# A change to a kernel

A Trainium2 kernel in Tile for eight cores. Each change is traced through the code before it is run; then its result is given, and at the end why.

## The inputs

From the reference program:

~~~python
D_MODEL = 1024
BATCH = 1
SEQ = 1024
DEPTH = 1
D_SSM = D_MODEL
SSM_GROUP = 16
N_SSM_GROUPS = D_SSM // SSM_GROUP
SSM_STATE = 64
DT_MIN = 1e-3
DT_MAX = 1e-1
D_CONV = D_MODEL
CONV_WIDTH = 31
D_FF = ((8 * D_MODEL // 3 + 127) // 128) * 128
FFN_RESIDUAL_SCALE = 0.5
D_IN_PROJ = D_SSM + 2 * D_CONV + 2 * D_MODEL
RMS_EPS = 1e-6
LN_EPS = 1e-5
kernel_name = "macaron_s5_conformer_gated_hybrid"
~~~

The reference program's inputs, by name, type and shape, before any split over the cores:

~~~text
x: bfloat16 [1, 1024, 1024]
norm_ffn1_g: bfloat16 [1, 1024]
w_ffn1_up: bfloat16 [1, 1024, 5632]
w_ffn1_down: bfloat16 [1, 2816, 1024]
norm_mix_g: bfloat16 [1, 1024]
w_in: bfloat16 [1, 1024, 5120]
ssm_a_re: bfloat16 [1, 64, 64]
ssm_a_im: bfloat16 [1, 64, 64]
ssm_log_dt: bfloat16 [1, 64]
ssm_b_re: bfloat16 [1, 64, 64, 16]
ssm_b_im: bfloat16 [1, 64, 64, 16]
ssm_c_re: bfloat16 [1, 64, 16, 64]
ssm_c_im: bfloat16 [1, 64, 16, 64]
ssm_d: bfloat16 [1, 1024]
w_ssm_glu: bfloat16 [1, 1024, 2048]
conv_dw_w: bfloat16 [1, 31, 1, 1024]
conv_dw_b: bfloat16 [1, 1024]
conv_ln_g: bfloat16 [1, 1024]
conv_ln_b: bfloat16 [1, 1024]
w_conv_pw: bfloat16 [1, 1024, 1024]
w_out: bfloat16 [1, 1024, 1024]
norm_ffn2_g: bfloat16 [1, 1024]
w_ffn2_up: bfloat16 [1, 1024, 5632]
w_ffn2_down: bfloat16 [1, 2816, 1024]
norm_final_g: bfloat16 [1024]
~~~

## The kernel

This version passes the check below. Parts that the changes do not touch are left out, as marked.

~~~python
import math
from contextlib import ExitStack
from concourse import bass, mybir
from concourse.libnrt import (
    PhysicalAddress,
    get_dma_mask_from_physical,
    logical_to_physical_core_id,
)
from concourse.masks import make_identity
BF = mybir.dt.bfloat16
F32 = mybir.dt.float32
ACT = mybir.ActivationFunctionType
OP = mybir.AluOpType
ALL = ("core_a", "core_b", "hbm")
D = 1024
DFF = 2816
HALF = DFF // 2
RMS_EPS = 1e-6
LN_EPS = 1e-5
HALVES = (slice(0, 512), slice(512, 1024))
PIECES = (slice(0, 512), slice(512, 768), slice(768, 1024))
MAGIC = 12582912.0
TWO_PI = 6.283185
# ... lines 24 to 26 left out
def input_shard_spec():
# ... lines 28 to 41 left out
    }
def phys_of(arm, r):
    base = arm.logical - arm.logical % 8
    return logical_to_physical_core_id(base + r, arm.node_id_4 & 1, trn_type="TRN2")
def kernel(tc, ins, outs):
    nc = tc.nc
    with (
        tc.sbuf_pool(name="ring", bufs=9) as ring,
        tc.sbuf_pool(name="const", bufs=1) as cp,
        tc.sbuf_pool(name="tmp", bufs=2) as tp,
        tc.psum_pool(name="ps", bufs=8) as pp,
    ):
        def ps(dtype=F32, n=512):
            return pp.tile([128, n], dtype, name="ps", tag="ps")
        with tc.manual_schedule():
            body(tc, nc, ins, outs[0], ring, cp, tp, ps)
def body(tc, nc, ins, out, ring, cp, tp, ps):
    V, S, G, T = nc.vector, nc.scalar, nc.gpsimd, nc.tensor
    groups = [list(range(8))]
    recv = cp.tile([128, D], F32, name="recv")
    h_all = cp.tile([128, 8, 8, 128], BF, name="h_all")
    y_all = cp.tile([128, 8, 128], BF, name="y_all")
    z_all = cp.tile([128, 8, 128], BF, name="z_all")
    x1 = cp.tile([128, D], F32, name="x1")
    junk = cp.tile([128, D], BF, name="junk")
    pid = nc.sync.partition_id()
    half = pid % 2
    xt = cp.tile([128, 2, D], BF, name="xt")
    xr = ins["x"][0]
    nc.sync.dma_start(out=xt[:, 0, :], in_=xr[bass.ds(half * 128, 128), :])
    nc.sync.dma_start(out=xt[:, 1, :], in_=xr[bass.ds(128 - half * 128, 128), :])
    V.memset(junk[:, 0:512], 1.0)
    ident = cp.tile([128, 128], BF, name="ident")
    make_identity(nc, ident[:])
    ident2 = cp.tile([128, 128], BF, name="ident2")
    V.tensor_scalar(ident2[:], ident[:], 2.0, None, op0=OP.mult)
    def wtile():
        return ring.tile([128, 8 * 512], BF, name="w", tag="w")
    def cols(src2d, c0, n):
        return src2d[:, c0 if not isinstance(c0, int) else slice(c0, c0 + n)].rearrange("(k p) n -> p k n", p=128)
    def load_cols(src2d, c0, n):
        t = wtile()
        v = t[:, : 8 * n].rearrange("p (k n) -> p k n", k=8)
        nc.sync.dma_start(out=v, in_=cols(src2d, c0, n))
        return v
    def load_pair(src2d, c0, c1, n, nk):
        t = wtile()
        r = []
        for i, c in enumerate((c0, c1)):
            v = t[:, i * 8 * n : (i + 1) * 8 * n].rearrange("p (k n) -> p k n", k=8)
            for k in range(0, 8, 8 if i else nk):
                k1 = 8 if i else k + nk
                nc.sync.dma_start(out=v[:, k:k1], in_=cols(src2d[k * 128 : k1 * 128, :], c, n))
            r.append(v)
        return r
    def load_rows(src2d, k0, nk):
        t = wtile()
        v = t[:, : nk * D].rearrange("p (k n) -> p k n", k=nk)
        nc.sync.dma_start(out=v, in_=src2d[k0 * 128 : (k0 + nk) * 128, :].rearrange("(k p) n -> p k n", p=128))
        return v
    q = nc.gpsimd
    rows8 = lambda nm: ins[nm][0].rearrange("(k p) -> k p", p=128)
    g1r = cp.tile([8, 128], BF, name="g1r")
    q.dma_start(out=g1r[:], in_=rows8("norm_ffn1_g"))
    sin, ssm = {}, {}
    sin["ldt"] = cp.tile([128, 8], BF, name="ldt")
    q.dma_start(out=sin["ldt"][:], in_=ins["ssm_log_dt"][0].partition_broadcast(128))
    arow = sin["arow"] = cp.tile([8, 4, 64], BF, name="arow")
    for i, nm in enumerate(("ssm_a_re", "ssm_a_im")):
        q.dma_start(out=arow[:, 2 * i, :], in_=ins[nm][0])
    cw = cp.tile([32, 128], BF, name="cw")
    lnr = cp.tile([24, 128], BF, name="lnr")
    nc.scalar.dma_start(out=cw[0:31, :], in_=ins["conv_dw_w"][0, :, 0, :])
    nc.scalar.dma_start(out=cw[31:32, :], in_=ins["conv_dw_b"][:, :])
    for i, nm in enumerate(("conv_ln_g", "conv_ln_b", "norm_ffn2_g")):
        nc.scalar.dma_start(out=lnr[i * 8 : i * 8 + 8, :], in_=rows8(nm))
    mhalf = cp.tile([128, 1], F32, name="mhalf")
    V.memset(mhalf[:], -0.5)
    hpi = cp.tile([128, 1], F32, name="hpi")
    V.memset(hpi[:], math.pi / 2)
    onef = cp.tile([128, 128], F32, name="onef")
    V.memset(onef[:], 1.0)
    ones = cp.tile([128, 1], BF, name="ones")
    V.memset(ones[:], 1.0 / D)
    dummy = cp.tile([128, 1], F32, name="dummy")
    dummy2 = cp.tile([1, 64], F32, name="dummy2")
    dummy3 = cp.tile([1, 64], BF, name="dummy3")
    def transpose_rows(src, n, nm):
        p = ps(BF, 1024)
        T.transpose(p[:, :n], src, ident[:n, :n])
        t = cp.tile([128, n], F32, name=nm)
        V.tensor_copy(t[:], p[:, :n])
        return t
    def rstd_of(parts, name):
        acc = None
        for p in parts:
            t = tp.tile([128, 1], F32, name="ms")
            if acc is None:
                V.tensor_scalar(t[:], p, 1.0 / D, RMS_EPS, op0=OP.mult, op1=OP.add)
            else:
                V.scalar_tensor_tensor(out=t[:], in0=p, scalar=1.0 / D, in1=acc[:], op0=OP.mult, op1=OP.add)
            acc = t
        r = cp.tile([128, 1], F32, name=name)
        G.tensor_tensor(out=r[:], in0=acc[:], in1=mhalf[:], op=OP.pow)
        return r
    def residual_norm(x, base, scale, psums, gb, name, hout):
        xg = tp.tile([128, 512], F32, name="xg", tag="t2")
        acc = None
        for i, (p, sl) in enumerate(zip(psums, PIECES)):
            V.scalar_tensor_tensor(out=x[:, sl], in0=p[:, : sl.stop - sl.start], scalar=scale, in1=base[:, sl], op0=OP.mult, op1=OP.add)
            s1 = tp.tile([128, 1], F32, name="ss")
            S.activation(junk[:, sl], x[:, sl], ACT.Square, accum_out=s1[:])
            if i < 2:
                cs = slice(i * 512, i * 512 + 256)
                G.tensor_tensor(out=xg[:, i * 256 : (i + 1) * 256], in0=x[:, cs], in1=gb[:, cs], op=OP.mult)
            t = tp.tile([128, 1], F32, name="ms")
            if acc is None:
                V.tensor_scalar(t[:], s1[:], 1.0 / D, RMS_EPS, op0=OP.mult, op1=OP.add)
            else:
                V.scalar_tensor_tensor(out=t[:], in0=s1[:], scalar=1.0 / D, in1=acc[:], op0=OP.mult, op1=OP.add)
            acc = t
        r = cp.tile([128, 1], F32, name="rstd" + name)
        G.tensor_tensor(out=r[:], in0=acc[:], in1=mhalf[:], op=OP.pow)
        for c in range(4):
            cs = slice(c * 256, (c + 1) * 256)
            if c % 2:
                V.scalar_tensor_tensor(out=hout[:, cs], in0=x[:, cs], scalar=r[:], in1=gb[:, cs], op0=OP.mult, op1=OP.mult)
            else:
                S.activation(hout[:, cs], xg[:, c * 128 : c * 128 + 256], ACT.Copy, scale=r[:])
    def transposed(src, dst):
        for h in range(2):
            p = ps(BF, 1024)
            for k in range(4):
                T.transpose(p[:, k * 128 : (k + 1) * 128], src[:, (h * 4 + k) * 128 : (h * 4 + k + 1) * 128], ident[:])
            o = dst[:, h * 4 : h * 4 + 4, :].rearrange("p k t -> p (k t)")
            if h:
                V.tensor_copy(o, p[:, :512])
            else:
                S.copy(o, p[:, :512])
    def to_partner(cc, src, dst, sem):
        for arm in tc.SwitchCoreId([mybir.EngineType.Pool], n=128):
            pd = phys_of(arm, arm.logical % 8 ^ 1)
            pa_ = PhysicalAddress.from_phys(pd)
            assert get_dma_mask_from_physical(arm.pa.phys, pd) == 0xFFFF
            cc.remote_dma_fused([
                bass.RemoteDMATransfer(
                    dma_engine_mask=0xFFFF,
                    srcs=[src],
                    dsts=[bass.Dst(dst, rid=pa_.rid, pnc=pa_.pnc, write_sem=sem.sem)],
                )
            ])
    def rms_bcast(wp, dgr):
        p = ps()
        T.matmul(p[:, 0:256], lhsT=onef[:], rhs=dgr[:].rearrange("p a t -> p (a t)"), start=True, stop=True)
        rbc = wp.tile([128, 256], F32, name="rbc")
        V.tensor_copy(rbc[:], p[:, 0:256])
        return rbc
    def ffn_up(wu, hx, split, rms, late):
        steps = []
        for c0 in range(0, HALF, 256):
            n = min(256, HALF - c0)
            steps.append((c0, n, load_pair(wu, bass.ds(half * HALF + c0, n), bass.ds(half * HALF + (DFF + c0), n), n, 4 if c0 == 0 else 8)))
        def mms(ps2, step, toks):
            for p, wt in zip(ps2, step[2]):
                for tok in toks:
                    for i in range(step[1] // 128):
                        for k in range(8):
                            if tok is None:
                                o, r = p[:, i * 256 : (i + 1) * 256], hx[:, :, k, :]
                            else:
                                o, r = p[:, i * 256 + tok * 128 : i * 256 + (tok + 1) * 128], hx[:, tok, k, :]
                            T.matmul(o, lhsT=wt[:, k, i * 128 : (i + 1) * 128], rhs=r, start=k == 0, stop=k == 7)
        pending = []
        def finish_late():
            o, a, b = pending.pop(0)
            V.tensor_tensor(out=o, in0=a, in1=b, op=OP.mult)
        def finish(ps2, step):
            w = step[1] // 128
            m = w * 256
            rb = rbc[:].unsqueeze(1).to_broadcast([128, w, 256])
            tok = lambda a: a.rearrange("p (a t) -> p a t", a=w)
            gt = tp.tile([128, 512], F32, name="gt", tag="t1")
            sg = tp.tile([128, 512], F32, name="sg", tag="t0")
            sr = tp.tile([128, 512], F32, name="sr", tag="t2")
# ... lines 226 to 229 left out
            if pending:
                finish_late()
            pending.append((gT[:, a : a + w, :].rearrange("p a t -> p (a t)"), sr[:, :m], ps2[1][:, :m]))
            hook(step[0] // 256)
        first = [(ps(), ps()) for st in steps[: max(split, 1)]]
        def part(i, ks):
            for k in ks:
                for ps2, st in zip(first, steps):
                    for p, wt in zip(ps2, st[2]):
                        T.matmul(p[:, i * 256 : i * 256 + 128], lhsT=wt[:, k, i * 128 : (i + 1) * 128], rhs=hx[:, 0, k, :], start=k == 0, stop=k == 7)
        if split:
            part(0, range(4))
            yield
            part(0, range(4, 8))
            part(1, range(8))
            yield
            for ps2, st in zip(first, steps):
                mms(ps2, st, (1,))
        else:
            mms(first[0], steps[0], (0, 1))
        rbc = rms()
        gT, hook = late()
        for ps2, st in zip(first, steps):
            finish(ps2, st)
        for st in steps[len(first) :]:
            ps2 = (ps(), ps())
            mms(ps2, st, (None,))
            finish(ps2, st)
        finish_late()
        yield
    def ffn_down(gT, wd, tok, pieces):
        r = []
        for sl in pieces:
            p = ps()
            for k in range(11):
                T.matmul(p[:, : sl.stop - sl.start], lhsT=gT[:, k, tok * 128 : (tok + 1) * 128], rhs=wd[k // 4][:, k % 4, sl], start=k == 0, stop=k == 10)
            r.append(p)
        return r
    cc1 = tc.collective(replica_groups=groups, shared_outs=[recv[:], h_all[:], y_all[:], z_all[:]], sems=4)
    wbs = ExitStack()
    with cc1 as cc:
        sems = cc.sems
        with tc.sbuf_pool(name="wa", bufs=1, reuse_waits="tile") as wp:
            h1T = wp.tile([128, 2, 8, 128], BF, name="h1T")
            junk2 = wp.tile([128, D], BF, name="junk2", tag="sx")
            gen = ssm_constants(nc, sin, cp, wp, tp, ps, ident, hpi, ssm)
            next(gen)
            p = ps()
            for i in range(6):
                T.matmul(p[:], lhsT=junk[:, 0:128], rhs=junk[:, 0:512], start=True, stop=True)
            g1c = transpose_rows(g1r[:], 8, "g1c")
            cw4 = wp.tile([32, 4, 4, 32], BF, name="cw4")
            V.tensor_copy(cw4[:], cw[:].rearrange("k (b c) -> k b c", b=4).unsqueeze(2).to_broadcast([32, 4, 4, 32]))
            p = ps(BF, 1024)
            for b in range(4):
                T.transpose(p[:, b * 32 : (b + 1) * 32], cw4[:, b].rearrange("k r c -> k (r c)"), ident[:32, :32])
            pv = p[:, :128].rearrange("p (b k) -> p b k", b=4)
            wcol = wp.tile([128, 4, 36], BF, name="wcol")
# ... lines 288 to 291 left out
            cb4 = cp.tile([128, 4], F32, name="cb4")
# ... lines 293 to 307 left out
            for i in range(2):
                ss = tp.tile([128, 1], F32, name="ss")
# ... lines 310 to 314 left out
            sin["b"] = [wp.tile([128, 8, 16], BF, name="bA"), wp.tile([128, 8, 16], BF, name="bB")]
            with nc.allow_non_contiguous_dma(reason="small parameter"):
                for t, nms in zip(sin["b"], (("ssm_b_re", "ssm_b_im"), ("ssm_b_im", "ssm_b_re"))):
                    for i, nm in enumerate(nms):
                        q.dma_start(out=t[i * 64 : (i + 1) * 64], in_=ins[nm][0].rearrange("g s i -> s g i"))
            av = arow[:].rearrange("g (a b) s -> g a b s", a=2)
            G.tensor_copy(av[:, :, 1, :], av[:, :, 0, :])
            crow = sin["crow"] = wp.tile([128, 3, 64], BF, name="crow")
            for i, nm in enumerate(("ssm_c_re", "ssm_c_im", "ssm_c_re")):
                q.dma_start(out=crow[:, i, :], in_=ins[nm][0].rearrange("g o s -> (g o) s"))
            dsk = sin["dsk"] = wp.tile([128, 8, 16], BF, name="dsk")
            q.dma_start(out=dsk[:].rearrange("i g o -> i (g o)"), in_=ins["ssm_d"][0].partition_broadcast(128))
            rst = [rstd_of([ssq[i][:]], "rstda%d" % i) for i in range(2)]
            dgr1 = cp.tile([128, 2, 128], F32, name="dgr1", tag="dgr")
            gmb = cp.tile([128, D], BF, name="gmb", tag="gb")
            q.dma_start(out=gmb[:], in_=ins["norm_mix_g"][0].partition_broadcast(128))
            def rms1():
                next(gen)
                for i in range(2):
                    V.tensor_scalar(dgr1[:, i, :], ident[:], rst[i][:], None, op0=OP.mult)
                return rms_bcast(wp, dgr1)
            def hook(i):
                if i == 0:
                    next(gen)
                if i < 5:
                    next(gen)
            g1T = wp.tile([128, 11, 256], BF, name="g1T")
            for _ in ffn_up(ins["w_ffn1_up"][0], h1T, 0, rms1, lambda: (g1T, hook)):
                pass
            wd = [load_rows(ins["w_ffn1_down"][0], k0, min(4, 11 - k0)) for k0 in (0, 4, 8)]
            win = ins["w_in"][0]
            wgate = [load_cols(win, 3 * D, 512)]
            wgate.append(load_cols(win, 3 * D + 512, 512))
            id32 = wp.tile([128, 32], BF, name="id32")
            V.tensor_tensor(out=id32[:], in0=ident[:, 0:32], in1=ident[:, 32:64], op=OP.add)
            V.tensor_tensor(out=id32[:], in0=id32[:], in1=ident[:, 64:96], op=OP.add)
            V.tensor_tensor(out=id32[:], in0=id32[:], in1=ident[:, 96:128], op=OP.add)
            next(gen)
            pa, pb = ffn_down(g1T, wd, 1, HALVES)
            send = wp.tile([128, D], F32, name="send", tag="sx")
            S.copy(send[:, 0:512], pa[:])
            S.copy(send[:, 512:1024], pb[:])
            to_partner(cc, send[:], recv[:], sems[0])
            next(gen)
            next(gen)
            cc.wait_inc(sems[0], 16, acquire=[recv[:]])
            nc.sync.dma_start(out=dummy2[:], in_=recv[0:1, 0:64])
            wgate.append(load_cols(win, 3 * D + 1024, 512))
            wgate.append(load_cols(win, 3 * D + 1536, 512))
            pcs = ffn_down(g1T, wd, 0, PIECES)
            V.scalar_tensor_tensor(out=x1[:], in0=recv[:], scalar=0.5, in1=xt[:, 0, :], op0=OP.mult, op1=OP.add)
            hb = cp.tile([128, D], BF, name="hb", tag="hb")
            residual_norm(x1, x1, 0.5, pcs, gmb, "m", hb)
            next(gen)
            hT = cp.tile([128, 8, 128], BF, name="hT")
            transposed(hb, hT)
            inc = cc.remote_dma_broadcast_einops(
                h_all[:].rearrange("p r k t -> p r (k t)"), hT[:].rearrange("p k t -> p (k t)"), remote_sem=sems[1], repeat="R p f -> S p R f"
            )
            next(gen)
            dgw = cp.tile([128, 4, 36, 32], BF, name="dgw")
            for b in range(4):
                G.tensor_tensor(
                    out=dgw[:, b],
                    in0=id32[:].unsqueeze(1).to_broadcast([128, 36, 32]),
                    in1=wcol[:, b].unsqueeze(2).to_broadcast([128, 36, 32]),
                    op=OP.mult,
                )
            cc.wait_inc(sems[1], inc, acquire=[h_all[:]])
        wp = wbs.enter_context(tc.sbuf_pool(name="wb", bufs=1, reuse_waits="tile"))
        tg = wp.tile([128, 2 * D], BF, name="tg")
        for c in range(4):
            w = wgate[c]
            p = ps()
            for k in range(8):
                T.matmul(p[:], lhsT=hT[:, k, :], rhs=w[:, k, :], start=k == 0, stop=k == 7)
            S.activation(tg[:, c * 512 : (c + 1) * 512], p[:], ACT.Tanh, scale=0.5)
        lnc = transpose_rows(lnr[:], 24, "lnc")
        S.activation(dummy[:], mhalf[:], ACT.Gelu_apprx_tanh)
        wuv = wtile()[:, : 8 * 384].rearrange("p (k s n) -> p k s n", k=8, s=3)
        for s in (0, 2, 1):
            nc.sync.dma_start(out=wuv[:, :, s, :], in_=win[:, bass.ds(pid * 128 + s * D, 128)].rearrange("(k p) n -> p k n", p=128))
        nc.sync.dma_start(out=dummy3[:], in_=tg[0:1, 0:64])
        zb = wp.tile([128, 4, 256], BF, name="zb")
        z4 = wp.tile([128, 4, 264], BF, name="z4")
        wc = wp.tile([128, 8, 129], BF, name="wc")
        ws = wp.tile([128, 8, 129], BF, name="ws")
        V.memset(z4[:, :, 0:8], 0.0)
        V.memset(wc[:, :, 0:1], 0.0)
        V.memset(ws[:, :, 0:1], 0.0)
        u = wp.tile([128, 8, 8, 16], BF, name="u", tag="c2")
        uT = wp.tile([128, 128, 8], BF, name="uT", tag="d2")
        U = wp.tile([128, 8, 128], BF, name="U", tag="e2")
        def project(p, s, h, k0=0, k1=8):
            for k in range(k0, k1):
                T.matmul(p[:], lhsT=wuv[:, k, s, :], rhs=h_all[:, h * 4 : h * 4 + 4, k, :], start=k == 0, stop=k == 7)
        def conv_in(h, pg, pv, split):
            th = tp.tile([128, 512], F32, name="th", tag="t0")
            S.activation(th[:], pg[:], ACT.Tanh, scale=0.5)
            V.scalar_tensor_tensor(
                out=zb[:, :, h * 128 : (h + 1) * 128].rearrange("p r t -> p t r"),
# ... lines 416 to 455 left out
        zsc = wp.tile([128, 8, 128], F32, name="zsc", tag="a4")
        wsc = wp.tile([128, 8, 128], F32, name="wsc", tag="b4")
# ... lines 458 to 467 left out
        def scan(h):
            gs = halves[h]
            t1 = tp.tile([128, 512], F32, name="t1")
            t2 = tp.tile([128, 512], F32, name="t2", tag="t2")
            V.tensor_tensor(out=t1[:], in0=pV[h][0][:], in1=fl(ssm["cos"][:, gs]), op=OP.mult)
            V.tensor_tensor(out=t2[:], in0=pV[h][1][:], in1=fl(ssm["sin"][:, gs]), op=OP.mult)
            V.tensor_tensor(out=fl(zsc[:, gs]), in0=t1[:], in1=t2[:], op=OP.add)
            V.tensor_tensor_scan(out=fl(wsc[:, gs]), data0=fl(ssm["dec"][:, gs]), data1=fl(zsc[:, gs]), initial=0.0, op0=OP.mult, op1=OP.add)
        def unrotate(h, eng):
            gs = halves[h]
            G.tensor_tensor(out=ws[:, gs, 1:129], in0=wsc[:, gs], in1=ssm["sin"][:, gs], op=OP.mult)
            eng.tensor_tensor(out=wc[:, gs, 1:129], in0=wsc[:, gs], in1=ssm["cos"][:, gs], op=OP.mult)
# ... lines 480 to 488 left out
        zc4 = wp.tile([128, 4, 256], BF, name="zc4")
        zc = wp.tile([128, 8, 4, 32], BF, name="zc")
        def conv(b):
            p = ps()
            for e in range(9):
                T.matmul(
                    p[:, 0:256],
                    lhsT=dgw[:, b, 4 * e : 4 * e + 4, :].rearrange("p r c -> p (r c)"),
                    rhs=z4[:, b, e : e + 256],
                    start=e == 0,
                    stop=e == 8,
                )
            V.tensor_scalar(zc4[:, b, :], p[:, 0:256], 0.5, cb4[:, b : b + 1], op0=OP.mult, op1=OP.add)
            for r in range(4):
                o = zc[32 * b : 32 * b + 32, :, 3 - r, :]
                i = zc4[32 * r : 32 * r + 32, b, :].rearrange("p (s t) -> p s t", s=8)
                (V.tensor_copy, V.tensor_copy, S.copy, G.tensor_copy)[r](o, i)
        yg = wp.tile([128, 8, 8, 16], BF, name="yg")
        yT = wp.tile([128, 8, 16, 8], BF, name="yT")
        def ssm_out(h):
            p = ps()
            for g4 in range(4):
                g = h * 4 + g4
                o = p[:, g4 * 128 : (g4 + 1) * 128]
                T.matmul(o, lhsT=U[:, g, :], rhs=ssm["T"][:, g, :], start=True, stop=False)
                T.matmul(o, lhsT=wc[:, g, 0:128], rhs=ssm["C"][:, g, :], start=False, stop=False)
                T.matmul(o, lhsT=ws[:, g, 0:128], rhs=ssm["Cx"][:, g, :], start=False, stop=True)
            S.activation(yg[:, :, h * 4 : h * 4 + 4, :], p[:].rearrange("c (g j o) -> c j g o", g=4, j=8), ACT.Gelu_apprx_tanh)
# ... lines 517 to 520 left out
        for j in range(8):
            T.transpose(yp[:, j * 128 : (j + 1) * 128], yg[:, j].rearrange("c g o -> c (g o)"), ident[:])
        for jh in range(2):
            o = yT[:, :, :, jh * 4 : jh * 4 + 4].rearrange("p r c j -> p j (r c)")
            i = yp[:, jh * 512 : jh * 512 + 512].rearrange("p (j c) -> p j c", j=4)
            if jh:
                V.tensor_copy(o, i)
            else:
                S.copy(o, i)
        inc_y = cc.remote_dma_broadcast_einops(y_all[:], yT[:].rearrange("p r c j -> p r (c j)"), remote_sem=sems[2], rearrange="R p S f -> S p R f")
        conv(1)
        conv(2)
        conv(3)
        S.activation(dummy[:], mhalf[:], ACT.Silu)
        inc_z = cc.remote_dma_broadcast_einops(z_all[:], zc[:].rearrange("p s r t -> p s (r t)"), remote_sem=sems[3], rearrange="R p S f -> S p R f")
        cc.wait_inc(sems[2], inc_y, acquire=[y_all[:]])
        cc.wait_inc(sems[3], inc_z, acquire=[z_all[:]])
    f_all = h_all[:].rearrange("p r k t -> p r (k t)")
    h2T = cp.tile([128, 2, 8, 128], BF, name="h2T", tag="xt")
    dg2 = cp.tile([128, 2, 128], F32, name="dg2")
    with tc.collective(replica_groups=groups, shared_outs=[h_all[:], h2T[:, 1], dg2[:, 1, :], recv[:]], sems=7) as cc:
        sems = cc.sems
        with wbs:
            def ln_stats():
                z2 = wp.tile([128, 8, 128], BF, name="z2", tag="c2")
                V.tensor_tensor(out=z2[:], in0=z_all[:], in1=z_all[:], op=OP.mult)
                pm = ps()
                for i, src in enumerate((z_all, z2)):
                    for k in range(8):
                        T.matmul(pm[:, i : i + 1], lhsT=src[:, k, :], rhs=ones[:], start=k == 0, stop=k == 7)
                mu = wp.tile([128, 2], F32, name="mu")
                V.tensor_copy(mu[:], pm[:, 0:2])
                var = wp.tile([128, 1], F32, name="var")
# ... lines 554 to 556 left out
                rs = wp.tile([128, 1], F32, name="rs")
                G.tensor_tensor(out=rs[:], in0=var[:], in1=mhalf[:], op=OP.pow)
                dgr = cp.tile([128, 2, 128], F32, name="dgr", tag="dgr")
                V.tensor_scalar(dgr[:, 0, :], ident[:], mu[:, 0:1], None, op0=OP.mult)
                V.tensor_scalar(dgr[:, 1, :], ident[:], rs[:], None, op0=OP.mult)
                return dgr
            zn = wp.tile([128, 8, 128], F32, name="zn", tag="b4")
            zm = wp.tile([128, 8, 128], F32, name="zm", tag="a4")
            zs = wp.tile([128, 8, 128], BF, name="zs", tag="d2")
            def layer_norm(dgr):
                pb = ps()
                T.matmul(pb[:, 0:256], lhsT=onef[:], rhs=dgr[:].rearrange("p a t -> p (a t)"), start=True, stop=True)
                bc = lambda a: a.unsqueeze(1).to_broadcast([128, 4, 128])
                for h in range(2):
                    ks = slice(h * 4, h * 4 + 4)
                    V.tensor_tensor(out=zm[:, ks], in0=z_all[:, ks], in1=bc(pb[:, 0:128]), op=OP.subtract)
                    V.tensor_tensor(out=zn[:, ks], in0=zm[:, ks], in1=bc(pb[:, 128:256]), op=OP.mult)
                    for k in range(h * 4, h * 4 + 4):
                        S.activation(
                            zs[:, k, :].rearrange("p (t r) -> p r t", r=4),
                            zn[:, k, :].rearrange("p (r t) -> p r t", r=4),
                            ACT.Silu,
                            scale=lnc[:, k : k + 1],
                            bias=lnc[:, 8 + k : 9 + k],
                        )
            wgl = ins["w_ssm_glu"][0]
            ya = wp.tile([128, D], BF, name="ya")
            wglu = [load_cols(wgl, o, 512) for o in (D, 0, D + 512, 512)]
            wpw = [load_cols(ins["w_conv_pw"][0], c * 512, 512) for c in range(2)]
            wo = [load_cols(ins["w_out"][0], c * 512, 512) for c in range(2)]
            nc.sync.dma_start(out=dummy3[:], in_=z_all[0:1, 0, 0:64])
            def glu(i):
                p = ps()
                for k in range(8):
                    T.matmul(p[:], lhsT=y_all[:, k, :], rhs=wglu[i][:, k, :], start=k == 0, stop=k == 7)
                return p
            def glu_out(c, pg, pv):
                cs = slice(c * 512, (c + 1) * 512)
                th = tp.tile([128, 512], F32, name="th", tag="t0")
                S.activation(th[:], pg[:], ACT.Tanh, scale=0.5)
                t1 = tp.tile([128, 512], F32, name="t1")
                V.scalar_tensor_tensor(out=t1[:], in0=th[:], scalar=1.0, in1=pv[:], op0=OP.add, op1=OP.mult)
                V.scalar_tensor_tensor(out=ya[:, cs], in0=tg[:, cs], scalar=1.0, in1=t1[:], op0=OP.add, op1=OP.mult)
            pg, pv = glu(0), glu(1)
            dgr = ln_stats()
# ... lines 602 to 606 left out
            yb = wp.tile([128, D], BF, name="yb", tag="e2")
            mT = wp.tile([128, 8, 128], BF, name="mT")
# ... lines 609 to 627 left out
            def out_proj(kh, c):
                for k in range(kh * 4, kh * 4 + 4):
                    T.matmul(po[c][:], lhsT=mT[:, k, :], rhs=wo[c][:, k, :], start=k == 0, stop=k == 7)
# ... lines 631 to 635 left out
            x2b = cp.tile([128, D], BF, name="x2b", tag="hb")
            ss = []
            def x2_half(i):
                sl = slice(i * 512, (i + 1) * 512)
                V.scalar_tensor_tensor(out=x2b[:, sl], in0=po[i][:], scalar=0.25, in1=x1[:, sl], op0=OP.mult, op1=OP.add)
            def h2_half(i):
                pt = ps(BF, 1024)
                for k in range(4):
                    T.transpose(pt[:, k * 128 : (k + 1) * 128], x2b[:, i * 512 + k * 128 : i * 512 + (k + 1) * 128], ident[:])
                if i:
                    V.tensor_tensor(
                        out=h2T[:, 0, 4:8, :],
                        in0=pt[:, :512].rearrange("p (k t) -> p k t", k=4),
                        in1=lnc[:, 20:24].unsqueeze(2).to_broadcast([128, 4, 128]),
                        op=OP.mult,
                    )
                else:
                    for k in range(4):
                        S.activation(h2T[:, 0, k, :], pt[:, k * 128 : (k + 1) * 128], ACT.Copy, scale=lnc[:, 16 + k : 17 + k])
            x2_half(0)
            out_proj(1, 1)
            h2_half(0)
            late2 = {}
            up2 = ffn_up(ins["w_ffn2_up"][0], h2T, 2, lambda: rms_bcast(late2["wp"], dg2), lambda: (late2["g2T"], lambda i: None))
            next(up2)
            x2_half(1)
            h2_half(1)
            next(up2)
            to_partner(cc, h2T[:, 0].rearrange("p k t -> p (k t)"), h2T[:, 1].rearrange("p k t -> p (k t)"), sems[0])
            for i, p in enumerate(po):
                sl = slice(i * 512, (i + 1) * 512)
                V.scalar_tensor_tensor(out=x1[:, sl], in0=p[:], scalar=0.25, in1=x1[:, sl], op0=OP.mult, op1=OP.add)
                s1 = tp.tile([128, 1], F32, name="ss")
                S.activation(junk[:, sl], x1[:, sl], ACT.Square, accum_out=s1[:])
                ss.append(s1[:])
            r2 = rstd_of(ss, "rstdf")
            V.tensor_scalar(dg2[:, 0, :], ident[:], r2[:], None, op0=OP.mult)
            to_partner(cc, dg2[:, 0, :], dg2[:, 1, :], sems[1])
            gfb = cp.tile([128, D], BF, name="gfb", tag="gb")
            q.dma_start(out=gfb[:], in_=ins["norm_final_g"][:].partition_broadcast(128))
            cc.wait_inc(sems[0], 16, acquire=[h2T[:, 1]])
            cc.wait_inc(sems[1], 16, acquire=[dg2[:, 1, :]])
        with tc.sbuf_pool(name="wc", bufs=1, reuse_waits="tile") as wp:
            g2T = wp.tile([128, 11, 256], BF, name="g2T")
            late2.update(wp=wp, g2T=g2T)
            next(up2)
            nc.sync.dma_start(out=dummy3[:], in_=h2T[0:1, 1, 0, 0:64])
            wd = [load_rows(ins["w_ffn2_down"][0], k0, min(4, 11 - k0)) for k0 in (0, 4, 8)]
            pa, pb = ffn_down(g2T, wd, 1, HALVES)
            send = wp.tile([128, D], F32, name="send")
            S.copy(send[:, 0:512], pa[:])
            V.tensor_copy(send[:, 512:1024], pb[:])
            to_partner(cc, send[:], recv[:], sems[2])
            cc.wait_inc(sems[2], 16, acquire=[recv[:]])
            pcs = ffn_down(g2T, wd, 0, PIECES)
            V.scalar_tensor_tensor(out=x1[:], in0=recv[:], scalar=0.5, in1=x1[:], op0=OP.mult, op1=OP.add)
            fo = wp.tile([128, D], BF, name="fo")
            residual_norm(x1, x1, 0.5, pcs, gfb, "z", fo)
            orow = out[0].rearrange("(r p) d -> p r d", p=128)
            nc.sync.dma_start(out=orow[:, 0, :], in_=fo[:])
            cuts = [slice(i * 256, (i + 1) * 256) for i in range(4)]
            for i, cs in enumerate(cuts):
                for arm in tc.SwitchCoreId([mybir.EngineType.Pool], n=128):
                    me = arm.logical % 8
                    if me and i == 0:
                        pd = phys_of(arm, 0)
                        pa_ = PhysicalAddress.from_phys(pd)
                        m = get_dma_mask_from_physical(arm.pa.phys, pd)
                        for c, sem in zip(cuts, sems[3:]):
                            cc.remote_dma_fused([
                                bass.RemoteDMATransfer(
# ... lines 707 to 711 left out
                    elif me == 0:
                        n = sum(bin(get_dma_mask_from_physical(phys_of(arm, r), arm.pa.phys)).count("1") for r in range(1, 8))
                        cc.wait_inc(sems[3 + i], n, acquire=[f_all[:, :, cs]])
                nc.sync.dma_start(out=orow[:, 1:8, cs], in_=f_all[:, 1:8, cs])
def ssm_constants(nc, sin, cp, wp, tp, ps, ident, hpi, res):
    V, S, G, T = nc.vector, nc.scalar, nc.gpsimd, nc.tensor
    n = [0]
    def small(shape, dtype=F32, pool=None):
        n[0] += 1
        return (pool or wp).tile(shape, dtype, name="sc%d" % n[0])
    mul = lambda o, a, b: V.tensor_tensor(out=o, in0=a, in1=b, op=OP.mult)
    add = lambda o, a, b: V.tensor_tensor(out=o, in0=a, in1=b, op=OP.add)
# ... lines 724 to 734 left out
    NP = 17
# ... lines 736 to 758 left out
    V.scalar_tensor_tensor(out=red[:], in0=rn[:], scalar=-C1, in1=th[:], op0=OP.mult, op1=OP.add)
    V.scalar_tensor_tensor(out=red[:], in0=rn[:], scalar=-C2, in1=red[:], op0=OP.mult, op1=OP.add)
# ... lines 761 to 764 left out
    yield
    def sincos(x, shape, eng, st, ct):
        t = small(shape)
        eng.tensor_scalar(t[:], x, MAGIC, MAGIC, op0=OP.add, op1=OP.subtract)
        eng.tensor_tensor(out=x, in0=x, in1=t[:], op=OP.subtract)
        S.activation(st, x, ACT.Sin, scale=TWO_PI)
        V.scalar_tensor_tensor(out=t[:], in0=x, scalar=-1.0, in1=x, op0=OP.mult, op1=OP.max)
        S.activation(ct, t[:], ACT.Sin, scale=-TWO_PI, bias=hpi[:])
# ... lines 773 to 809 left out
    def pw(a, j0, nj):
        return a[:, j0 : j0 + nj, :].rearrange("p j g -> p g j").unsqueeze(3).to_broadcast([128, 8, nj, 16])
    def vv(a, nj):
        return a[:].unsqueeze(2).to_broadcast([128, 8, nj, 16])
    def begin(p1, x, p2, y, j0, nj):
        w1 = wp.tile([128, 8, 9, 16], F32, name="w1", tag="w1")
        w2 = wp.tile([128, 8, 9, 16], F32, name="w2", tag="w2")
        G.tensor_tensor(out=w2[:, :, :nj], in0=pw(p2, j0, nj), in1=vv(y, nj), op=OP.mult)
        mul(w1[:, :, :nj], pw(p1, j0, nj), vv(x, nj))
        return w1[:, :, :nj], w2[:, :, :nj]
    Bs = small([128, 8, 8, 16], BF)
    Bxs = small([128, 8, 8, 16], BF)
# ... lines 822 to 827 left out
    for t in range(2):
        T.transpose(cps[:, t * 128 : (t + 1) * 128], crow[:, t : t + 2].rearrange("p a s -> p (a s)"), ident[:])
    cA = small([128, 8, 16])
    cB = small([128, 8, 16])
    f = lambda t, sl: t[sl].rearrange("p g o -> p (g o)")
    lo, hi = slice(0, 64), slice(64, 128)
    V.tensor_copy(f(cA, lo), cps[0:64, 0:128])
    V.tensor_scalar(f(cA, hi), cps[64:128, 0:128], -1.0, None, op0=OP.mult)
    V.tensor_scalar(f(cB, slice(0, 128)), cps[:, 128:256], -1.0, None, op0=OP.mult)
    yield
    sub(Bxs[:], *w)
    Call = small([128, 8, 9, 16], BF, cp)
    Cx = small([128, 8, 8, 16], BF, cp)
    res["C"] = Call[:].rearrange("p g j o -> p g (j o)")[:, :, 16:144]
    Cd = Call[:].rearrange("p g j o -> p g (j o)")[:, :, 0:128]
    res["Cx"] = Cx[:].rearrange("p g j o -> p g (j o)")
    w = begin(pc, cA, psn, cB, 0, 9)
    yield
    add(Call[:], *w)
    yield
    w = begin(pc, cB, psn, cA, 1, 8)
    dmat = small([128, 8, 8, 16], BF)
    for g in range(8):
        G.tensor_tensor(
            out=dmat[:, g],
            in0=ident[:].rearrange("p (j o) -> p j o", j=8),
            in1=sin["dsk"][:, g].unsqueeze(1).to_broadcast([128, 8, 16]),
            op=OP.mult,
        )
    yield
    sub(Cx[:], *w)
    f8 = small([128, 8])
# ... lines 860 to 863 left out
    ph = wp.tile([128, 8, 128], F32, name="ph", tag="w1")
    mul(ph[:], cf[:].unsqueeze(1).to_broadcast([128, 8, 128]), f8[:].unsqueeze(2).to_broadcast([128, 8, 128]))
    res["cos"] = small([128, 8, 128], F32, cp)
    res["sin"] = small([128, 8, 128], F32, cp)
    t = wp.tile([128, 8, 128], F32, name="pht", tag="w2")
    V.tensor_scalar(t[:], ph[:], MAGIC, MAGIC, op0=OP.add, op1=OP.subtract)
    sub(ph[:], ph[:], t[:])
    S.activation(res["sin"][:], ph[:], ACT.Sin, scale=TWO_PI)
    V.scalar_tensor_tensor(out=t[:], in0=ph[:], scalar=-1.0, in1=ph[:], op0=OP.mult, op1=OP.max)
    S.activation(res["cos"][:], t[:], ACT.Sin, scale=-TWO_PI, bias=hpi[:])
    res["dec"] = small([128, 8, 128], F32, cp)
    G.tensor_copy(res["dec"][:], mag[:, 8, :].unsqueeze(2).to_broadcast([128, 8, 128]))
    G.memset(res["dec"][:, :, 0:1], 0.0)
    yield
    for nm, src in (("B", Bs), ("Bx", Bxs)):
        p = ps(BF, 1024)
        for g in range(8):
            T.transpose(p[:, g * 128 : (g + 1) * 128], src[:, g].rearrange("p j i -> p (j i)"), ident[:])
        res[nm] = small([128, 8, 128], BF, cp)
        S.copy(res[nm][:].rearrange("p g s -> p (g s)"), p[:])
    yield
    Tz = small([128, 8, 128], BF, cp)
    res["T"] = Tz
    tps = []
    for h in range(2):
        p = ps()
        for g4 in range(4):
            g = h * 4 + g4
            for j in range(8):
                T.matmul(p[:, g4 * 128 + 16 * j : (g4 + 1) * 128], lhsT=bpad[:, g, 112 - 16 * j : 240 - 16 * j], rhs=Cd[:, g, : 128 - 16 * j], start=j == 0, stop=j == 7)
        tps.append(p)
    yield
    for h, p in enumerate(tps):
        V.tensor_tensor(
# ... lines 898 to 901 left out
        )
    yield
~~~

## The check

Each version is built for the chip and then run in the instruction-level simulator with its race detector on. The run must end, and the outputs must be finite and agree with the reference within bounds. A version can fail by a data race, a semaphore race, a deadlock, NaN or inf, wrong values, a read of memory that it has not written, or a refusal by the build. The simulator fills memory that was never written with NaN and refuses most reads of bytes that still belong to an earlier tile. Tile gives a tile its slot at its first write; tiles of one tag take their slots in the order in which the code first writes them, while other ready work may be reordered; a deadlock over slots is found when the kernel is built.

## Change 1, to the kernel above

~~~diff
--- before.py
+++ after.py
@@ -67,6 +67,8 @@
     pid = nc.sync.partition_id()
     half = pid % 2
     xt = cp.tile([128, 2, D], BF, name="xt")
+    hTp = xt[:, 1, :]
+    tg = recv[:].bitcast(BF)
     xr = ins["x"][0]
     nc.sync.dma_start(out=xt[:, 0, :], in_=xr[bass.ds(half * 128, 128), :])
     nc.sync.dma_start(out=xt[:, 1, :], in_=xr[bass.ds(128 - half * 128, 128), :])
@@ -146,7 +148,14 @@
         return r
     def residual_norm(x, base, scale, psums, gb, name, hout):
         xg = tp.tile([128, 512], F32, name="xg", tag="t2")
-        acc = None
+        sums, accs = [], []
+        def mean(i):
+            t = tp.tile([128, 1], F32, name="ms")
+            if i:
+                V.scalar_tensor_tensor(out=t[:], in0=sums[i][:], scalar=1.0 / D, in1=accs[-1][:], op0=OP.mult, op1=OP.add)
+            else:
+                V.tensor_scalar(t[:], sums[i][:], 1.0 / D, RMS_EPS, op0=OP.mult, op1=OP.add)
+            accs.append(t)
         for i, (p, sl) in enumerate(zip(psums, PIECES)):
             V.scalar_tensor_tensor(out=x[:, sl], in0=p[:, : sl.stop - sl.start], scalar=scale, in1=base[:, sl], op0=OP.mult, op1=OP.add)
             s1 = tp.tile([128, 1], F32, name="ss")
@@ -154,14 +163,12 @@
             if i < 2:
                 cs = slice(i * 512, i * 512 + 256)
                 G.tensor_tensor(out=xg[:, i * 256 : (i + 1) * 256], in0=x[:, cs], in1=gb[:, cs], op=OP.mult)
-            t = tp.tile([128, 1], F32, name="ms")
-            if acc is None:
-                V.tensor_scalar(t[:], s1[:], 1.0 / D, RMS_EPS, op0=OP.mult, op1=OP.add)
-            else:
-                V.scalar_tensor_tensor(out=t[:], in0=s1[:], scalar=1.0 / D, in1=acc[:], op0=OP.mult, op1=OP.add)
-            acc = t
+            sums.append(s1)
+            if i:
+                mean(i - 1)
+        mean(2)
         r = cp.tile([128, 1], F32, name="rstd" + name)
-        G.tensor_tensor(out=r[:], in0=acc[:], in1=mhalf[:], op=OP.pow)
+        G.tensor_tensor(out=r[:], in0=accs[-1][:], in1=mhalf[:], op=OP.pow)
         for c in range(4):
             cs = slice(c * 256, (c + 1) * 256)
             if c % 2:
@@ -187,7 +194,7 @@
                 bass.RemoteDMATransfer(
                     dma_engine_mask=0xFFFF,
                     srcs=[src],
-                    dsts=[bass.Dst(dst, rid=pa_.rid, pnc=pa_.pnc, write_sem=sem.sem)],
+                    dsts=[bass.Dst(dst(arm.logical) if callable(dst) else dst, rid=pa_.rid, pnc=pa_.pnc, write_sem=sem.sem)],
                 )
             ])
     def rms_bcast(wp, dgr):
@@ -196,7 +203,7 @@
         rbc = wp.tile([128, 256], F32, name="rbc")
         V.tensor_copy(rbc[:], p[:, 0:256])
         return rbc
-    def ffn_up(wu, hx, split, rms, late):
+    def ffn_up(wu, hx, split, lead, rms, late):
         steps = []
         for c0 in range(0, HALF, 256):
             n = min(256, HALF - c0)
@@ -247,6 +254,9 @@
                 mms(ps2, st, (1,))
         else:
             mms(first[0], steps[0], (0, 1))
+        for st in steps[len(first) : lead]:
+            first.append((ps(), ps()))
+            mms(first[-1], st, (None,))
         rbc = rms()
         gT, hook = late()
         for ps2, st in zip(first, steps):
@@ -265,7 +275,7 @@
                 T.matmul(p[:, : sl.stop - sl.start], lhsT=gT[:, k, tok * 128 : (tok + 1) * 128], rhs=wd[k // 4][:, k % 4, sl], start=k == 0, stop=k == 10)
             r.append(p)
         return r
-    cc1 = tc.collective(replica_groups=groups, shared_outs=[recv[:], h_all[:], y_all[:], z_all[:]], sems=4)
+    cc1 = tc.collective(replica_groups=groups, shared_outs=[recv[:], h_all[:], y_all[:], z_all[:], hTp], sems=6)
     wbs = ExitStack()
     with cc1 as cc:
         sems = cc.sems
@@ -339,16 +349,16 @@
                 if i < 5:
                     next(gen)
             g1T = wp.tile([128, 11, 256], BF, name="g1T")
-            for _ in ffn_up(ins["w_ffn1_up"][0], h1T, 0, rms1, lambda: (g1T, hook)):
+            for _ in ffn_up(ins["w_ffn1_up"][0], h1T, 0, 2, rms1, lambda: (g1T, hook)):
                 pass
             wd = [load_rows(ins["w_ffn1_down"][0], k0, min(4, 11 - k0)) for k0 in (0, 4, 8)]
             win = ins["w_in"][0]
-            wgate = [load_cols(win, 3 * D, 512)]
-            wgate.append(load_cols(win, 3 * D + 512, 512))
+            wgate = [load_cols(win, bass.ds(half * D + (3 * D + c * 512), 512), 512) for c in range(2)]
             id32 = wp.tile([128, 32], BF, name="id32")
             V.tensor_tensor(out=id32[:], in0=ident[:, 0:32], in1=ident[:, 32:64], op=OP.add)
             V.tensor_tensor(out=id32[:], in0=id32[:], in1=ident[:, 64:96], op=OP.add)
             V.tensor_tensor(out=id32[:], in0=id32[:], in1=ident[:, 96:128], op=OP.add)
+            next(gen)
             next(gen)
             pa, pb = ffn_down(g1T, wd, 1, HALVES)
             send = wp.tile([128, D], F32, name="send", tag="sx")
@@ -356,11 +366,16 @@
             S.copy(send[:, 512:1024], pb[:])
             to_partner(cc, send[:], recv[:], sems[0])
             next(gen)
-            next(gen)
             cc.wait_inc(sems[0], 16, acquire=[recv[:]])
             nc.sync.dma_start(out=dummy2[:], in_=recv[0:1, 0:64])
-            wgate.append(load_cols(win, 3 * D + 1024, 512))
-            wgate.append(load_cols(win, 3 * D + 1536, 512))
+            wuv = wtile()[:, : 8 * 384].rearrange("p (k s n) -> p k s n", k=8, s=3)
+            for s in (0, 2, 1):
+                nc.sync.dma_start(out=wuv[:, :, s, :], in_=win[:, bass.ds(pid * 128 + s * D, 128)].rearrange("(k p) n -> p k n", p=128))
+            wgl = ins["w_ssm_glu"][0]
+            wglu = [load_cols(wgl, D, 512)]
+            def later_weights():
+                nc.sync.dma_start(out=dummy3[:], in_=h_all[0:1, 7, 0, 0:64])
+                wglu.extend([load_cols(wgl, o, 512) for o in (0, D + 512, 512)])
             pcs = ffn_down(g1T, wd, 0, PIECES)
             V.scalar_tensor_tensor(out=x1[:], in0=recv[:], scalar=0.5, in1=xt[:, 0, :], op0=OP.mult, op1=OP.add)
             hb = cp.tile([128, D], BF, name="hb", tag="hb")
@@ -368,33 +383,38 @@
             next(gen)
             hT = cp.tile([128, 8, 128], BF, name="hT")
             transposed(hb, hT)
+            to_partner(cc, hT[:].rearrange("p k t -> p (k t)"), hTp, sems[4])
             inc = cc.remote_dma_broadcast_einops(
                 h_all[:].rearrange("p r k t -> p r (k t)"), hT[:].rearrange("p k t -> p (k t)"), remote_sem=sems[1], repeat="R p f -> S p R f"
             )
             next(gen)
             dgw = cp.tile([128, 4, 36, 32], BF, name="dgw")
-            for b in range(4):
+            def dgw_block(b):
                 G.tensor_tensor(
                     out=dgw[:, b],
                     in0=id32[:].unsqueeze(1).to_broadcast([128, 36, 32]),
                     in1=wcol[:, b].unsqueeze(2).to_broadcast([128, 36, 32]),
                     op=OP.mult,
                 )
+            dgw_block(0)
+            cc.wait_inc(sems[4], 16, acquire=[hTp])
+            dgw_block(1)
             cc.wait_inc(sems[1], inc, acquire=[h_all[:]])
+            later_weights()
+            dgw_block(2)
+            dgw_block(3)
         wp = wbs.enter_context(tc.sbuf_pool(name="wb", bufs=1, reuse_waits="tile"))
-        tg = wp.tile([128, 2 * D], BF, name="tg")
-        for c in range(4):
-            w = wgate[c]
-            p = ps()
-            for k in range(8):
-                T.matmul(p[:], lhsT=hT[:, k, :], rhs=w[:, k, :], start=k == 0, stop=k == 7)
-            S.activation(tg[:, c * 512 : (c + 1) * 512], p[:], ACT.Tanh, scale=0.5)
+        tgs = [wp.tile([128, D], BF, name="tg%d" % i) for i in range(2)]
+        for src, t in zip((hT[:], hTp.rearrange("p (k t) -> p k t", k=8)), tgs):
+            for c in range(2):
+                p = ps()
+                for k in range(8):
+                    T.matmul(p[:], lhsT=src[:, k, :], rhs=wgate[c][:, k, :], start=k == 0, stop=k == 7)
+                S.activation(t[:, c * 512 : (c + 1) * 512], p[:], ACT.Tanh, scale=0.5)
+        nc.sync.dma_start(out=tg[:, bass.ds(half * D, D)], in_=tgs[0][:])
+        to_partner(cc, tgs[1][:], lambda r: tg[:, r % 2 * D : (r % 2 + 1) * D], sems[5])
         lnc = transpose_rows(lnr[:], 24, "lnc")
         S.activation(dummy[:], mhalf[:], ACT.Gelu_apprx_tanh)
-        wuv = wtile()[:, : 8 * 384].rearrange("p (k s n) -> p k s n", k=8, s=3)
-        for s in (0, 2, 1):
-            nc.sync.dma_start(out=wuv[:, :, s, :], in_=win[:, bass.ds(pid * 128 + s * D, 128)].rearrange("(k p) n -> p k n", p=128))
-        nc.sync.dma_start(out=dummy3[:], in_=tg[0:1, 0:64])
         zb = wp.tile([128, 4, 256], BF, name="zb")
         z4 = wp.tile([128, 4, 264], BF, name="z4")
         wc = wp.tile([128, 8, 129], BF, name="wc")
@@ -533,6 +553,7 @@
         conv(3)
         S.activation(dummy[:], mhalf[:], ACT.Silu)
         inc_z = cc.remote_dma_broadcast_einops(z_all[:], zc[:].rearrange("p s r t -> p s (r t)"), remote_sem=sems[3], rearrange="R p S f -> S p R f")
+        cc.wait_inc(sems[5], 16, acquire=[recv[:]])
         cc.wait_inc(sems[2], inc_y, acquire=[y_all[:]])
         cc.wait_inc(sems[3], inc_z, acquire=[z_all[:]])
     f_all = h_all[:].rearrange("p r k t -> p r (k t)")
@@ -579,9 +600,7 @@
                             scale=lnc[:, k : k + 1],
                             bias=lnc[:, 8 + k : 9 + k],
                         )
-            wgl = ins["w_ssm_glu"][0]
             ya = wp.tile([128, D], BF, name="ya")
-            wglu = [load_cols(wgl, o, 512) for o in (D, 0, D + 512, 512)]
             wpw = [load_cols(ins["w_conv_pw"][0], c * 512, 512) for c in range(2)]
             wo = [load_cols(ins["w_out"][0], c * 512, 512) for c in range(2)]
             nc.sync.dma_start(out=dummy3[:], in_=z_all[0:1, 0, 0:64])
@@ -656,7 +675,7 @@
             out_proj(1, 1)
             h2_half(0)
             late2 = {}
-            up2 = ffn_up(ins["w_ffn2_up"][0], h2T, 2, lambda: rms_bcast(late2["wp"], dg2), lambda: (late2["g2T"], lambda i: None))
+            up2 = ffn_up(ins["w_ffn2_up"][0], h2T, 2, 2, lambda: rms_bcast(late2["wp"], dg2), lambda: (late2["g2T"], lambda i: None))
             next(up2)
             x2_half(1)
             h2_half(1)
@@ -679,7 +698,7 @@
             g2T = wp.tile([128, 11, 256], BF, name="g2T")
             late2.update(wp=wp, g2T=g2T)
             next(up2)
-            nc.sync.dma_start(out=dummy3[:], in_=h2T[0:1, 1, 0, 0:64])
+            nc.sync.dma_start(out=dummy2[:], in_=dg2[0:1, 1, 0:64])
             wd = [load_rows(ins["w_ffn2_down"][0], k0, min(4, 11 - k0)) for k0 in (0, 4, 8)]
             pa, pb = ffn_down(g2T, wd, 1, HALVES)
             send = wp.tile([128, D], F32, name="send")
@@ -845,6 +864,13 @@
     yield
     add(Call[:], *w)
     yield
+    for nm, src in (("B", Bs), ("Bx", Bxs)):
+        p = ps(BF, 1024)
+        for g in range(8):
+            T.transpose(p[:, g * 128 : (g + 1) * 128], src[:, g].rearrange("p j i -> p (j i)"), ident[:])
+        res[nm] = small([128, 8, 128], BF, cp)
+        S.copy(res[nm][:].rearrange("p g s -> p (g s)"), p[:])
+    yield
     w = begin(pc, cB, psn, cA, 1, 8)
     dmat = small([128, 8, 8, 16], BF)
     for g in range(8):
@@ -875,13 +901,6 @@
     G.tensor_copy(res["dec"][:], mag[:, 8, :].unsqueeze(2).to_broadcast([128, 8, 128]))
     G.memset(res["dec"][:, :, 0:1], 0.0)
     yield
-    for nm, src in (("B", Bs), ("Bx", Bxs)):
-        p = ps(BF, 1024)
-        for g in range(8):
-            T.transpose(p[:, g * 128 : (g + 1) * 128], src[:, g].rearrange("p j i -> p (j i)"), ident[:])
-        res[nm] = small([128, 8, 128], BF, cp)
-        S.copy(res[nm][:].rearrange("p g s -> p (g s)"), p[:])
-    yield
     Tz = small([128, 8, 128], BF, cp)
     res["T"] = Tz
     tps = []
~~~

### Trace

1. The hunks, in order.
 - Aliases `hTp` (`xt[:, 1, :]`) and `tg` (`recv` as bf16, [128, 2048]).
 - `residual_norm`: each mean runs one piece later.
 - `to_partner`: `dst` may be a function of the sending core.
 - `ffn_up`: new `lead`; steps below it run their matmuls before `rms()`.
 - `cc1`: `hTp` shared, six semaphores.
 - FFN1: lead 2; `wgate` is two tiles at `half * D + 3 * D`; one `next(gen)` moves ahead of `ffn_down`; `wuv` and the GLU weights load earlier.
 - `hT` goes to the partner on `sems[4]`; `dgw` is split into blocks.
 - Gate: own and partner tokens go to `tgs[0]`, `tgs[1]`; a local DMA and a remote write on `sems[5]` fill `tg`; that wait comes after `inc_z`.
 - Old weight loads are removed; FFN2 gets lead 2; a gate DMA now reads `dg2`.
 - `ssm_constants`: the B/Bx transposes come earlier.

2. `residual_norm`. Trip 0 appends s1 only. Trip 1 runs `mean(0)`, trip 2 runs `mean(1)`, then `mean(2)`. Tag "ss" has two slots: s1 of trip 2 reuses that of trip 0, which `mean(0)` read in trip 1. "ms" has two slots: the third t replaces the first, whose reader `mean(1)` came earlier on Vector. The sum is the same, and no cycle arises.

3. `lead`. FFN1 has six steps (256 × 5, then 128). `first` starts with one pair; `steps[1:2]` adds another, so four PSUM banks are held, plus one for `rms_bcast`: five of eight. The first `finish` leaves `ps2[1]` pending; the second `finish` drains it. The Tensor queue needs no bank whose reader stands behind it. The remaining loop starts at `steps[2]`. For FFN2 `steps[2:2]` is empty. Parts of `finish` are left out, but they are unaltered.

4. Generator order. The calls made before the final two are still 11: one at the start, one in `rms1`, six in the hooks, then two plus one instead of one plus two. The moved block keeps one yield. It needs `Bs` and `Bxs`; `sub(Bxs[:], *w)` stands before `Call`. The pending w1/w2 pair was consumed by `add(Call[:], *w)`, and the next `begin` follows the block. After the send comes the cos/sin/dec segment, then `tps`, then the last, so the consumers find their tables filled.

5. Ring slots. The order is up 0–5, wd 6–8, wgate 9–10, wuv 11, wglu 12–15, wpw 16–17, wo 18–19, up2 from 20. Tile 12 reuses tile 3's slot, 15 needs wd tile 6, and 18 needs wgate 9. Each earlier reader precedes the later consumer on Tensor. `wglu` keeps the offsets D, 0, D+512, 512. In pool wb, 4096 bytes of `tg` become twice 2048, so space does not grow.

6. Gate columns. On an even core wgate covers 3D to 3D+1023; `tgs[0]` holds own tokens and goes to tg columns 0:1024. `tgs[1]` holds the partner's tokens; the sender's parity places it in columns 0:1024 of the odd partner. The odd core writes 1024:2048 locally. The halves are disjoint and the values right. `sems[4]` and `sems[5]` each get 16 increments from one transfer under mask 0xFFFF, with one wait each.

7. Can the partner overwrite `hTp` while this core still reads `xt[:, 1, :]` for FFN1? Partner's hT needs its x1, which needs this core's `send`, which comes from the FFN over that token and its norm. The norm lines are partly left out (308 to 314), but their outputs feed `send`. That data chain orders those reads before the write.

8. Can the second collective's write to `recv` meet reads of `tg`? The partner's `send` there is computed from this core's h2T, which follows out_proj and so the gate products. `glu_out` reads columns 0:1024; the conv-side consumer is left out. `cc.wait_inc(sems[5], 16, acquire=[recv[:]])` precedes the printed tg reads. The printed part closes.

9. The first collective now writes `recv` twice: at the FFN1 exchange and as `tg`. Which local accesses lie between? Two: `in0=recv[:]` in the x1 instruction, and `nc.sync.dma_start(out=dummy2[:], in_=recv[0:1, 0:64])`. The Vector read feeds x1, hb, hT and `to_partner(cc, hT..., hTp, sems[4])`; the partner's `tgs[1]` is computed after its wait on `sems[4]`. That read is ordered.

10. Does the dummy2 DMA have such a chain? It reads partition 0, bytes 0 to 255 of `recv`. On an odd core the even partner writes tg columns 0:1024, bytes 0 to 2047 of every partition, so the bytes overlap. On an even core the remote bytes are 2048 to 4095, and the local DMA into bytes 0 to 2047 is one whose dependency on dummy2 is tracked locally.
 The odd core's hT goes through Vector, Scalar, Tensor and Pool instructions; dummy2's output feeds none of them. wd and wgate loads were issued before it. wuv and wglu come behind it on the SP queue, yet neither is consumed before hT is sent. The Trainium skill's DMA page says completion is not FIFO per issuing engine and only the full semaphore count shows that all data has landed.
 The odd core's own DMA into `tg` should wait for dummy2, but it writes the other half, and the even partner's write does not depend on it. The collective's entry precedes dummy2, and `sems[5]` is waited on after the remote write. So no printed edge goes from the completion of dummy2 to the even core's write.

11. Could elapsed time hide it? A norm, transposes, a remote transfer and sixteen matmuls lie between, so the bytes would be read long before and the values stay right. Time is not an order, and a detector that follows semaphore edges reports a read and a write without one. One that looks only at overlap in time would not.

12. Remaining places. `later_weights` reads h_all after its acquire; the next remote write to h_all is in the second collective, whose entry follows. The `dg2` gate reads an acquired F32 half into F32 dummy2. `dgw_block` runs while id32 and wcol live, and before `conv`. The gate matmuls' operands are bf16 in SBUF and their outputs one bank wide.

13. Weighing: values, slots, semaphores and space hold. The remaining fault is the odd core's dummy2 read of `recv` against the even partner's write to `tg`, with no edge on any schedule. A race report is the likelier outcome; a pass remains possible if the distance in time satisfies the check.

Verdict before the run: it fails with a data race (chance of passing: 39 in 100).

### Result

The version failed with a data race.

~~~text
concourse.bass_interp.WorkerRaceCondition: Worker process crashed during simulation: 4 (exit code 1), 6 (exit code 1)
Worker 4 raised bass_rust.RaceCondition: Multi-core race on recv_108: prior op issued by core 3, current op issued by core 2 (detected on core 3)
WRITE(recv_108) without proper synchronization with prior op READ(recv_108) that updates DMAHW1_88 to 64, but this WRITE only waited on DMAHW1_88 >= 48. The prior op is SDMA packets on HWDGE queue of SP (qSPDynamicHW) engines 0,1,2,3,4,5,6,7,8,9,10,11,12,13,14,15 (#20 on engine 0).
Prior Instruction I-861 :  SP DMACopy wait:S[DMAHW1_88]>=48 out=[dt.float32@dummy2_150_set:[[64, 1], [4, 16], [1, 4]]] in=[dt.float32@recv_108_set:[[1024, 1], [4, 16], [1, 4]]] queue=qSPDynamicHW mode=Copy oob_is_err=True cce_op=AluOpType.bypass single_packet=False ant_dge_precooked=False  update:S[DMAHW1_88]+=16 layer=timed_kernel
Current Instruction I-1210 :  PL RemoteDMAHostgenTriggerAnt wait:S[monotonic_255]>=R[Pool_monotonic_255_cnt] out=[dt.bfloat16@recv_108_set:[[2048, 128], [1, 1024]]] in=[dt.bfloat16@tg1_1161_set:[[1024, 128], [1, 1024]]] local_sem_update=SyncUpdate(sync_type='semaphore', id=128, ant_name='DMAHOSTGEN0_88', update_mode='sem-add-imm', update_value=16, update_reg=None) dma_engine_masks=[65535] alu_ops=[0] n_srcs=[1] n_dsts=[1] dst_core_ids=[7] dst_routing_ids=[0] dst_write_sems=[106] dst_write_sem_names=['collective_5_88'] src_core_ids=[256] src_read_sems=[256] src_read_sem_names=['']  layer=timed_ [cut]
Prior Instruction Traceback:
File "kernel.py", line 57, in kernel
body(tc, nc, ins, outs[0], ring, cp, tp, ps)
File "kernel.py", line 370, in body
nc.sync.dma_start(out=dummy2[:], in_=recv[0:1, 0:64])
Current Instruction Traceback:
File "kernel.py", line 57, in kernel
body(t
~~~

## Trying a fix

Step 10 found this: core 3's dummy2 read of recv_108, I-861, raises DMAHW1_88 to 64, while core 2's tg1_1161 write, I-1210, has seen only 48. A wait on dummy2 must enter core 3's hT chain; Vector, which writes half of hT, supplies it before the send.

~~~diff
--- before.py
+++ after.py
@@ -383,4 +383,5 @@
             next(gen)
             hT = cp.tile([128, 8, 128], BF, name="hT")
+            V.tensor_copy(dummy2[:, 0:1], dummy2[:, 1:2])
             transposed(hb, hT)
             to_partner(cc, hT[:].rearrange("p k t -> p (k t)"), hTp, sems[4])
~~~

The Vector copy reads what the DMA wrote, so it waits for 64. Vector's later copy into hT, the send on sems[4], the partner's matmuls and tgs[1] carry that edge to the remote write. No tile, space or count is added, and the DMA waits for nothing behind Vector's copy. The local dynamic write of tg beside the remote half may still hide a second report. Chance of passing: 72 in 100.

The patched version passed the check.

The run confirms that the Vector wait closes the reported pair and that no second fault shows; the patched version was not run on a chip. It cures the fault by adding a real edge. The copy runs on every core, though on even cores the remote half misses the bytes read, so there it only ties `hT` to `dummy2`. The forecast's doubt about the dynamic local write of `tg` brought no report. The rest of the change stays, and the printed code shows no other place to mend.

## Why change 1 failed

The deciding rule is the message's: a remote write must be ordered behind the full count of an earlier read of the same bytes. The Trainium skill's page on DMA agrees that only the full semaphore count shows completion.

Before the change `tg` was a tile of its own in pool `wb`, so the first collective wrote `recv` remotely only once and no remote write followed the gate read there.

On a chip the 256-byte read would be long finished before the write arrives, so only the checker objects (not run).

The trace in hindsight. The verdict was right. Step 10 decided it, and its account of the missing edge holds. Recounts agree: five of eight banks, 11 generator calls before the final two, ring tiles 0 to 19, 256 bytes read.

The result settles the doubt of step 11: distance in time does not satisfy this detector. Step 3 leans on `finish`, step 7 on left-out norm lines and step 8 on an unseen consumer; the pass of the patched version gives no sign against them. No second fault was named.

To carry over. When a buffer that a peer fills once is reused for a second remote write, list every local access between the two that touches the bytes of the second write, gate DMAs included, and check that the completion of each is ordered before that write, for example through the message that the peer's data depends on.
